# A change to a kernel

A Trainium2 kernel in raw Bass. Each change is traced through the code before it is run; then its result is given, and at the end why.

## The inputs

From the reference program:

~~~python
D_MODEL = 1024
BATCH = 1
SEQ = 128
DEPTH = 4
DEC_BATCH = 1
DEC_SEQ = 256
PAST_LEN = 128
GRID_W = 64
N_MIXERS = 3
N_GMLP_LAYERS = (DEPTH + 2) // 3
N_SSD_LAYERS = (DEPTH + 1) // 3
N_HGRN_LAYERS = DEPTH // 3
ALPHA = (2.0 * DEPTH) ** 0.25
BETA = (8.0 * DEPTH) ** -0.25
LN_EPS = 1e-5
GMLP_CHUNK = 128
GMLP_WIDTH = 2 * D_MODEL
GMLP_GROUPS = 8
GMLP_GROUP_DIM = GMLP_WIDTH // GMLP_GROUPS
SSD_INNER = 2 * D_MODEL
SSD_HEADDIM = 64
SSD_HEADS = SSD_INNER // SSD_HEADDIM
SSD_GROUPS = 4
SSD_STATE = 128
SSD_CONV = 3
SSD_CHUNK = 128
SSD_CONV_DIM = SSD_INNER + 2 * SSD_GROUPS * SSD_STATE
SSD_IN_DIM = SSD_INNER + SSD_CONV_DIM + 2 * SSD_HEADS
HGRN_HEADS = 8
HGRN_KDIM = 128
HGRN_VDIM = D_MODEL // HGRN_HEADS
HGRN_KW = HGRN_HEADS * HGRN_KDIM
HGRN_VW = HGRN_HEADS * HGRN_VDIM
HGRN_CHUNK = 64
HGRN_IN_DIM = 3 * HGRN_KW + 2 * HGRN_VW
N_EXPERTS = 16
N_EXPERT_GROUPS = 4
EXPERTS_PER_GROUP = N_EXPERTS // N_EXPERT_GROUPS
TOP_K = 2
D_EXPERT = 256
~~~

The reference program's inputs, by name, type and shape:

~~~text
x_prompt: float32 [1, 128, 1024]
x_sample: float32 [1, 256, 1024]
state_ssd: float32 [1, 1, 2, 32, 64, 128]
state_hgrn: float32 [1, 1, 2, 8, 128, 128]
c: float32 [1, 1024]
c_ctx: float32 [1024]
w_mod: float32 [4, 1024, 6144]
b_mod: float32 [4, 6144]
ln_g: float32 [4, 2, 1024]
ln_b: float32 [4, 2, 1024]
gmlp_w_in: float32 [2, 1024, 4096]
gmlp_ln_g: float32 [2, 2048]
gmlp_ln_b: float32 [2, 2048]
gmlp_w_s: float32 [2, 8, 128, 128]
gmlp_b_s: float32 [2, 8, 128]
gmlp_w_out: float32 [2, 2048, 1024]
ssd_w_in: float32 [1, 1024, 5184]
ssd_conv_w: float32 [1, 3, 3072]
ssd_conv_b: float32 [1, 3072]
ssd_dt_bias: float32 [1, 2, 32]
ssd_a_log: float32 [1, 2, 32]
ssd_d_skip: float32 [1, 32]
ssd_norm_g: float32 [1, 2048]
ssd_w_out: float32 [1, 2048, 1024]
hgrn_w_in: float32 [1, 1024, 5120]
hgrn_lb_logits: float32 [4, 2, 1024]
hgrn_norm_g: float32 [1, 128]
hgrn_w_out: float32 [1, 1024, 1024]
moe_w_router: float32 [1024, 16]
moe_b_router: float32 [16]
moe_w_gu: float32 [4, 16, 1024, 512]
moe_w_down: float32 [4, 16, 256, 1024]
~~~

## The kernel

This version passes the check below. Parts that the changes do not touch are left out, as marked.

~~~python
import math
from contextlib import ExitStack
import concourse.bass as bass
import numpy as np
from concourse import mybir
F32 = mybir.dt.float32
F32R = mybir.dt.float32r
U32 = mybir.dt.uint32
I32 = mybir.dt.int32
BF16 = mybir.dt.bfloat16
ALU = mybir.AluOpType
ACT = mybir.ActivationFunctionType
AX = mybir.AxisListType
P = 128
# ... lines 15 to 18 left out
NT = T // P
# ... lines 20 to 24 left out
NE, NG, EG = 16, 4, 4
DE = 256
SH, SP_, SG_, SN = 32, 64, 4, 128
SI = SH * SP_
# ... lines 29 to 34 stand in the diff
RING = 8
SPL = 4
MODC = 6 * D // 256
MOD_GROUP = MODC // 6
# ... lines 39 to 55 left out
def moe_order(l):
    mods, order = moe_mods(l), []
    for s in range(STEPS):
        order += [("A", s), ("B", s)] + ([("M", mods[s])] if s in mods else []) + ([("D", s - 1)] if s else [])
# ... lines 60 to 96 left out
    slots, fills, before, held, count, narrow, i = [], [], [], {}, [0] * RING, 0, 0
# ... lines 98 to 117 left out
    def link(self, ins):
        self.n += 1
        ins.then_inc(self.sem, 1)
        self.eng.wait_ge(self.sem, self.n)
def trunk(nc, A, O):
# ... lines 123 to 135 left out
    with ctx:
# ... lines 137 to 169 left out
        def ar(name, shape, dt=F32, kb=0.0):
            return at(name, shape, dt, AR + int(kb * KB))
# ... lines 172 to 222 left out
        xs = ar("xs", [P, 16, T], F32, 0)
        syh = ar("syh", [P, 16, T], F32R, 24)
        syl = ar("syl", [P, 16, T], F32R, 48)
# ... lines 226 to 234 stand in the diff
        dend = ar("dend", [P, NT, 64], F32, 76.25)
        edec = ar("edec", [P, NT, 64], F32, 77)
        ea = ar("ea", [P, 64], F32, 77.75)
        se = [ar("se0", [P, 2, 4, P], F32, 78), ar("se1", [P, 2, 4, P], F32, 67.5)]
        sce = [ar("sce0", [P, 2, 4, P], F32, 82), yr("sce1", [P, 2, 4, P], F32, 8)]
        swt = ar("swt", [P, 4, P], F32, 86)
# ... lines 241 to 250 left out
        dtw = ar("dtw", [P, 6, NT * 64], F32, 82)
# ... lines 252 to 274 left out
        ps = ctx.enter_context(nc.psum_tensor("ps", [P, 8, 512], F32))
        def bank(b):
            return ps[:, b, 0:T]
        raw_in = [sem(f"raw_in{i}") for i in range(RING)]
        hst_out = [sem(f"hst_out{d}") for d in range(2)]
        names = """cols_in x_in consts_set hi_ready lo_ready sub_done w_sub wq_ready mac_step pe_mod_used mod_row mod_summed mod_read cond_ready
            h32_ready hh_ready hl_ready y_ready mean_done diff_ready sq_ready sq_added var_done std_ready norm_ready x_ready
            v_evac v_norm u_evac rows_done rows_read mix_done a_ready s32_ready sh_ready sl_ready gmlp_in
# ... lines 283 to 291 stand in the diff
            hms_done hstd rr_ready bc_done g_evac hg_act gated hon_ready hoh_ready hol_ready hmask_set conv_pad st_out edec_ready lb_act lb_vec""".split()
        S = {n: sem(n) for n in names}
        block = ctx.enter_context(nc.Block())
        def c_(name, i, n=1):
            return cols[:, COL[name] + i:COL[name] + i + n]
        @block.sync
        def _(sp):
            def load(c, src):
                p = held_before[c]
                if p is None:
                    if slot_of[c] >= RAW:
                        sp.wait_ge(S["sub_done"], nth[2 * c])
                elif chunk_rows[p] > 0:
                    sp.wait_ge(S["sub_done"], nth[2 * p] + 2)
                elif chunk_rows[p] == -2:
                    sp.wait_ge(S["pe_mod_used"], pe_mod_at.index(p) + 1)
                elif chunk_rows[p] == 0:
                    sp.wait_ge(S["mac_step"], 4 * (mod_at.index(p) + 1))
                else:
                    sp.wait_ge(S["moe_used"], used[p])
                fill(c, src)
            def fill(c, src):
                dst = ring[:, slot_of[c], :].rearrange("p (k n) -> p k n", k=src.shape[1])
                sp.dma_start(dst, src).then_inc(raw_in[slot_of[c]], 16)
# ... lines 316 to 328 left out
            sp.dma_start(cols[:, :], A["cols"]).then_inc(S["cols_in"], 16)
            mview = [A["w_mod"][l].rearrange("(q k p) (g n) -> g q p k n", p=P, k=2, n=D) for l in range(DEPTH)]
            for j in range(START_MODS):
                load_mod(0, j // 2 + MOD_GROUP * (j % 2))
                if j == 3:
                    sp.dma_start(x[:, :, :], A["x_t"]).then_inc(S["x_in"], 16)
                    sp.dma_start(h32[:, :, 0:LS], A["pos_t"]).then_inc(S["x_in"], 16)
                    sp.dma_start(ident[:, :], A["masks"][:, 0:P]).then_inc(S["x_in"], 16)
                    sp.dma_start(le0[:, :], A["masks"][:, P:2 * P]).then_inc(S["const_in"], 16)
                    sp.dma_start(wrt[:, :, :], A["w_router"].rearrange("(k p) e -> p k e", p=P)).then_inc(S["router_in"], 16)
            for l in range(DEPTH):
                kind = ("gmlp", "ssd", "hgrn")[l % 3]
                if kind == "gmlp":
                    g = l // 3
                    win = v8(A["gmlp_w_in"][g])
                    if l:
                        for c in range(EARLY):
                            load(places[l, "v"][c], win[8 + c])
                        sp.wait_ge(S["hl_ready"], 8 * (l + 1))
                    sp.dma_start(gws[:, :, :], A["gmlp_ws"][g]).then_inc(S["gmlp_in"], 16)
                    sp.dma_start(gbs[:, :, :], A["gmlp_bs"][g:g + 1, :].partition_broadcast(P)).then_inc(S["gmlp_in"], 16)
# ... lines 350 to 354 left out
                    run_out(l, v16(A["gmlp_w_out"][g]))
                elif kind == "ssd":
                    w = A["ssd_w_in"][0]
                    run((l, "dt"), 0, 1, v8(w[:, SSD_IN - 256:SSD_IN]))
                    wx = v8(w[:, SI:2 * SI + 2 * SG_ * SN])
# ... lines 360 to 366 stand in the diff
                    for g in range(SG_):
                        if g:
                            sp.wait_ge(S["y_read"], 6 * g)
                        else:
                            sp.wait_ge(S["acs_done"], 2)
                        sp.dma_start(s0[:, :, :], A["s_ssd"][:, :, g * 512:(g + 1) * 512].rearrange("d n c -> n d c")).then_inc(S["s0_in"], 16)
                        if g in (1, 2):
                            run((l, "z"), 2 * g + 2, 2 * g + 4, z)
                    run_out(l, v16(A["ssd_w_out"][0]))
                else:
                    w = v8(A["hgrn_w_in"][0])
                    run((l, "q"), 0, EARLY, w)
                    sp.wait_ge(S["hl_ready"], 8 * (l + 1))
                    sp.dma_start(lvl[:, :, :], A["levels"]).then_inc(S["hgrn_in"], 16)
                    sp.dma_start(hs0[:, :, :, :], A["s_hgrn"]).then_inc(S["hgrn_in"], 16)
# ... lines 382 to 388 left out
                    run_out(l, v8(A["hgrn_w_out"][0]))
                gu_ = A["moe_w_gu"][l].rearrange("e (c k p) n -> e c p k n", p=P, c=2)
                dn = A["moe_w_down"][l].rearrange("e (k p) n -> e p k n", p=P)
                first = {}
                for what, j in moe_order(l):
# ... lines 394 to 397 left out
                    if w >= NG and not first:
                        sp.wait_ge(S["gid_ready"], l + 1)
                        for i in range(NW - NG):
                            first[NG + i] = sp.value_load(gidx[0:1, i:i + 1], min_val=0, max_val=NE - EG)
                    one = slice(w * EG + e, w * EG + e + 1) if w < NG else bass.ds(first[w] + e, 1)
                    load(places[l, what][j], dn[one][0] if what == "D" else gu_[one][0][int(what == "B")])
            sp.wait_ge(S["x_ready"], 8 * (2 * DEPTH + 1))
            sp.dma_start(O["y_t"], x[:, :, :]).then_inc(S["out_done"], 16)
            sp.wait_ge(S["out_done"], 16)
            sp.wait_ge(S["st_out"], 16 * 2 * SG_)
            for d in range(2):
                sp.wait_ge(hst_out[d], 16 * HH)
# ... lines 410 to 422 left out
        def act_ssd(act, l, feed):
            for j in range(24):
                s = sb((l, "xs"), j)
                if j == 0:
                    feed(sb((l, "dt")) + 3)
                    act.wait_ge(S["dt_vec"], 1)
                    act.activation(dtw[:, 2, :], dtw[:, 1, :], ACT.Exp).then_inc(S["dt_act"], 1)
# ... lines 430 to 435 stand in the diff
                                   ACT.Exp).then_inc(S["dt_act"], 1)
                    act.wait_ge(S["conv_pad"], 1)
                feed(s + 3)
                act.wait_ge(S["sub_done"], nth[s] + 1)
                if j >= 2:
                    act.wait_ge(S["conv_ready"], j - 1)
                act.activation(stg[:, j % 2, 1:LC + 1], ps[:, j % 4, 0:LC], ACT.Copy)
                act.activation(stg[:, j % 2, LC + 3:T + 3], ps[:, j % 4, LC:T], ACT.Copy).then_inc(S["stage_ready"], 1)
# ... lines 444 to 449 left out
            for n in range(15):
                act.wait_ge(S["xpose_done"], n + 1)
                t, g = divmod(n, 5)
# ... lines 453 to 460 stand in the diff
                    act.wait_ge(S["stout_read"], 2 * g + d + 1)
                    act.dma_start(O["n_ssd"][d][:, g * 512:(g + 1) * 512],
# ... lines 463 to 470 stand in the diff
                        elif u % 6 == 3:
                            act.wait_ge(S["st_done"], 4 * g + 4)
                        else:
                            act.wait_ge(S["ydone"], u - 1)
                        act.activation(sce[u % 2][:, :, :, :].rearrange("p d r n -> p d (r n)"),
                                       ps[:, 2 * (u % 2):2 * (u % 2) + 2, :], ACT.Exp).then_inc(S["ce_exp"], 1)
# ... lines 477 to 481 left out
            for j in range(17):
                if j % 2 == 0 and j < 8:
                    feed(sb((l, "z"), SCAN_Z + j // 2) + 3)
                if j % 2 == 0 and 2 <= j < 10:
# ... lines 486 to 489 left out
                    act.activation(szt[:, f % 2, :], bank(f % 4), ACT.Silu).then_inc(S["z_act"], 1)
                if j:
# ... lines 492 to 496 left out
                    act.activation(syh[:, j - 1, :], sgy[:, (j - 1) % 2, :], ACT.Copy).then_inc(S["syh_ready"], 1)
            feed(sb((l, "out")) + 3)
            act.wait_ge(S["rms_done"], 16)
            act.activation(srr[:, :], bank(6), ACT.Sqrt, bias=eps[:, 0:1], scale=0.5).then_inc(S["rms_std"], 1)
            for m in range(8):
                feed(sb((l, "out"), 2 * m + 2) + 3)
        def pool_ssd(pool, l, feed):
            pool.memset(stg[:, :, :], 0.0).then_inc(S["conv_pad"], 1)
            feed(sb((l, "z")) + 3)
            for u in range(24):
                if (u % 6) // 2:
                    t, g = (u % 6) // 2, u // 6
                    n = sum(1 for v in range(u) if (v % 6) // 2)
                    pool.wait_ge(S["ce_exp"], n + 1)
                    e = sce[u % 2][:, :, :, :].rearrange("p d r n -> p (d r) n")
                    pool.tensor_tensor(e, e,
                                       bc[:, 4 + g, toks(t)].unsqueeze(1).to_broadcast([P, 8, P]), ALU.mult).then_inc(S["ce_ready"], 1)
                if z_of(u) is not None:
                    feed(sb((l, "z"), z_of(u)) + 3)
            for j in range(16):
                feed(sb((l, "z"), min(SCAN_Z + j // 2, 15)) + 3)
                pool.wait_ge(S["syh_ready"], j + 1)
                pool.tensor_tensor(syl[:, j, :], sgy[:, j % 2, :], syh[:, j, :].bitcast(F32), ALU.subtract).then_inc(S["syl_ready"], 1)
        def pe_ssd(pe, l, claim, release, full, by_token, out_tiles, product, row_blocks, full_block):
            s = sb((l, "dt"))
            pe.wait_ge(S["lo_ready"], nth[s] + 2)
            claim(4, "dt_vec", 1)
# ... lines 524 to 532 left out
            for j in range(2):
                pe.wait_ge(S["lo_ready"], nth[sb((l, "xs"), j)] + 1)
                claim(j, "stage_ready", j + 1)
                first.append((j, full_block(sb((l, "xs"), j), bank(j)), 1))
            row_blocks(l, *first)
            for j in range(24):
                s = sb((l, "xs"), j)
                pe.wait_ge(S["lo_ready"], nth[s] + 1)
                if j >= 2:
                    claim(j % 4, "stage_ready", j + 1)
# ... lines 543 to 549 stand in the diff
                        for d in range(2):
                            c = t * 64 + d * 32
                            ins = pe.matmul(ps[:, 4, c:c + 32], tri[:, d, :], dta[:, t, d * 32:(d + 1) * 32], start=True, stop=True)
                    ins.then_inc(S["acs_done"], 1)
                    pe.matmul(ps[:, 5, 0:NT * 64], ones[:, :], dta[:, :, :].rearrange("p t h -> p (t h)"), start=True,
                              stop=True).then_inc(S["acs_done"], 1)
            pe.wait_ge(S["dt_act"], 5)
# ... lines 557 to 563 left out
                ins.then_inc(S["xpose_done"], 1)
            pe.wait_ge(S["xbc_ready"], 24)
            def seg(u):
                t, h0 = (u % 6) // 2, (u // 6) * 8 + (u % 2) * 4
# ... lines 568 to 574 stand in the diff
                    for r in range(4):
                        ins = pe.matmul(ps[:, 2 * (u % 2) + d, r * P:(r + 1) * P],
                                        dta[:, t, d * 32 + h0 + r:d * 32 + h0 + r + 1].to_broadcast([P, P]), tri[:, d, :],
                                        start=True, stop=True)
                ins.then_inc(S["seg_done"], 1)
            def z_half(f, part):
# ... lines 581 to 584 left out
                for k in range(4 * part, 4 * part + 4):
                    w = slice(k * P, (k + 1) * P)
                    ins = product(bank(4 + f % 2), whi[:, nth[s] % SPL, w], wlo[:, nth[s] % SPL, w], hh[:, k, :], hl[:, k, :],
# ... lines 588 to 590 left out
            for g in range(SG_):
                claim(6 + g % 2, "cb_read", g + 1)
                if g:
                    pe.wait_ge(S["w_ready"], 6 * g)
                for t in range(NT):
                    ins = pe.matmul(ps[:, 6 + g % 2, toks(t)], bc[:, g, toks(t)], bc[:, 4 + g, toks(t)], start=True, stop=True)
                ins.then_inc(S["cb_done"], 1)
                for j, (t, d) in enumerate(STATES):
                    pe.wait_ge(S["xdd_ready"], 4 * g + j + 1)
                    if j < 2:
                        claim(4 + j, "stout_read", 2 * g + j + 1)
                    else:
                        claim(2 + j, "s1_ready", 2 * g + j - 1)
                    pe.matmul(ps[:, 4 + j % 2, :], bt[:, t, g * SN:(g + 1) * SN], xdd[:, j % 2, :], start=True,
                              stop=True).then_inc(S["st_done"], 1)
# ... lines 606 to 608 left out
                for u in range(6 * g, 6 * g + 6):
# ... lines 610 to 614 left out
                    pe.wait_ge(S["cb_read"], g + 1)
                    pe.wait_ge(S["w_ready"], u + 1)
                    if t:
                        n = sum(1 for v in range(u) if (v % 6) // 2)
                        pe.wait_ge(S["ce_ready"], n + 1)
                        pe.wait_ge(S["s1_ready"], 2 * g + 2)
                    claim(6 + u % 2, "y_read", u + 1)
                    for r in range(4):
                        o = ps[64 * (r % 2):64 * (r % 2) + 64, 6 + u % 2, (r // 2) * P:(r // 2 + 1) * P]
                        hc = slice((4 * q + r) * SP_, (4 * q + r + 1) * SP_)
                        ins = pe.matmul(o, xt[:, t, g * 512 + hc.start:g * 512 + hc.stop], swt[:, r, :], start=True, stop=(t == 0))
# ... lines 626 to 628 left out
                    ins.then_inc(S["ydone"], 1)
                    if z_of(u) is not None:
                        z_half(z_of(u), 1)
            for b in range(4):
                release[b] = (S["w_ready"], 24)
            def squares(j):
                pe.wait_ge(S["gsq_ready"], j + 1)
                pe.matmul(bank(6), mean_d[:, :], ssq[:, j % 2, :], start=(j == 0),
                          stop=(j == 15)).then_inc(S["rms_done"], 1)
            claim(6, "rms_std", 1)
            for j in range(16):
                if j % 2 == 0 and j < 8:
# ... lines 641 to 644 left out
                    full(s, bank(f % 4), hh, hl)
# ... lines 646 to 650 left out
        def dve_ssd(dve, l, link, start_residual, residual, out_chunk_mods, mod_take):
            w3 = lambda n: dtw[:, n, :].rearrange("p (t h) -> p t h", t=NT)
            dve.wait_ge(S["sub_done"], nth[sb((l, "dt"))] + 2)
            link(dve.tensor_tensor(w3(0), ps[:, 4, 0:NT * 64].rearrange("p (t h) -> p t h", t=NT),
                                   c_("dtb", 0, 64).unsqueeze(1).to_broadcast([P, NT, 64]), ALU.add))
            link(dve.tensor_scalar(dtw[:, 1, :], dtw[:, 0, :], -1.0, None, ALU.mult))
            dve.tensor_tensor(dtw[:, 1, :], dtw[:, 1, :], dtw[:, 0, :], ALU.min).then_inc(S["dt_vec"], 1)
            dve.wait_ge(S["dt_act"], 1)
            dve.tensor_scalar(dtw[:, 3, :], dtw[:, 2, :], 1.0, None, ALU.add).then_inc(S["dt_vec"], 1)
            dve.wait_ge(S["dt_vec"], 2)
            link(dve.tensor_scalar(dtw[:, 5, :], dtw[:, 3, :], -1.0, None, ALU.add))
            link(dve.tensor_tensor(dtw[:, 5, :], dtw[:, 2, :], dtw[:, 5, :], ALU.subtract))
            link(dve.reciprocal(dtw[:, 1, :], dtw[:, 3, :]))
            link(dve.tensor_tensor(dtw[:, 5, :], dtw[:, 5, :], dtw[:, 1, :], ALU.mult))
# ... lines 665 to 670 stand in the diff
            dve.wait_ge(S["acs_done"], 2)
# ... lines 672 to 677 stand in the diff
                dve.wait_ge(S["stage_ready"], j + 1)
                if j >= 2:
                    dve.wait_ge(S["xbc_ready"], j - 1)
                a, n = ctm[:, j % 2, 0:T + 2], T + 2
                link(dve.tensor_scalar(a, stg[:, j % 2, 0:n], c_("convw", j), c_("convb", j), ALU.mult, ALU.add))
                link(dve.scalar_tensor_tensor(out=a, in0=stg[:, j % 2, 1:n + 1], scalar=c_("convw", 24 + j), in1=a, op0=ALU.mult, op1=ALU.add))
                dve.scalar_tensor_tensor(out=a, in0=stg[:, j % 2, 2:n + 2], scalar=c_("convw", 48 + j), in1=a, op0=ALU.mult,
# ... lines 685 to 701 stand in the diff
                for i in range(2):
                    f = 4 * g + 2 * q + i
                    ins = dve.scalar_tensor_tensor(out=xs[:, f, toks(t)], in0=xs[:, f, toks(t)], scalar=c_("dskip", f),
                                                   in1=ps[:, 6 + u % 2, i * P:(i + 1) * P], op0=ALU.mult, op1=ALU.add)
                ins.then_inc(S["y_read"], 1)
            dve.wait_ge(S["xpose_read"], 15)
            for g in range(SG_):
                if g:
                    y_out(6 * g - 1)
                for j, (t, d) in enumerate(STATES):
                    if 4 * g + j >= 2:
                        dve.wait_ge(S["st_done"], 4 * g + j - 1)
                    dve.tensor_tensor(by_head(xdd[:, j % 2, :]), by_head(xt[:, t, g * 512:(g + 1) * 512]), heads(dend, t, d, g),
                                      ALU.mult).then_inc(S["xdd_ready"], 1)
                dve.wait_ge(S["s0_in"], 16 * (g + 1))
                for j in (2, 3):
                    t, d = STATES[j]
# ... lines 719 to 744 stand in the diff
                        f = z_pair(u)
                        dve.wait_ge(S["z_act"], f + 2)
                        dve.wait_ge(S["y_read"], 6 * g)
                        dve.tensor_tensor(xs[:, f:f + 2, :], xs[:, f:f + 2, :], ps[:, 4:6, 0:T], ALU.mult).then_inc(S["gz_ready"], 2)
            y_out(23)
            dve.wait_ge(S["y_read"], 24)
# ... lines 751 to 763 left out
            for m in range(KD):
                out_chunk_mods(l, m, 1)
                dve.wait_ge(S["sub_done"], nth[sb((l, "out"), 2 * m + 1)] + 1)
                link(dve.tensor_tensor(sout[:, m % 2, :], bank(m % 4), srr[:, :], ALU.mult))
# ... lines 768 to 770 left out
        def act_hgrn(act, l, feed):
            feed(sb((l, "q")) + 3)
            act.wait_ge(S["lb_vec"], 1)
            act.activation(lbt2[:, 0:64], lbt2[:, 0:64], ACT.Exp).then_inc(S["lb_act"], 1)
            for j in range(8):
# ... lines 776 to 778 left out
                act.activation(hq[:, j, :], bank(j % 4), ACT.Copy).then_inc(S["q_evac"], 1)
            for j in range(16):
# ... lines 781 to 783 left out
                act.activation(hk[:, j // 8, j % 8, :], bank(j % 4), ACT.Sigmoid).then_inc(S["f_act"], 1)
            for c in range(4):
# ... lines 786 to 788 left out
                for t in range(NT):
                    ins = act.activation(hv[:, t, c * 256:(c + 1) * 256], ps[:, 3 * (c % 2) + t, 0:256], ACT.Copy)
                ins.then_inc(S["vi_evac"], 1)
                if c < 2:
                    act.wait_ge(S["k_ready"], 8 * (c + 1))
                    act.activation(hf[:, c, :, :], hf[:, c, :, :], ACT.Ln).then_inc(S["f_ln"], 1)
            feed(sb((l, "g")) + 3)
            def head_over(h):
                act.wait_ge(S["o_done"], h + 1)
                act.activation(hq[:, h, :], bank(2), ACT.Copy)
                act.activation(hk[:, 1, h, :], bank(2), ACT.Square).then_inc(S["o_read"], 1)
            def key_decay(h, i):
# ... lines 801 to 805 left out
                act.activation(hkh[:, n % 2, :], hf[:, d, h, toks(t)], ACT.Exp, scale=-1.0,
                               bias=hf[:, d, h, last:last + 1]).then_inc(S["kh_exp"], 1)
            def state_decay(h):
                for j in (2, 3):
# ... lines 810 to 813 left out
                    act.activation(hed[:, d:d + 1], hf[:, d, h, last:last + 1], ACT.Exp).then_inc(S["edec_ready"], 1)
            def state_out(h, j):
# ... lines 816 to 818 left out
                act.activation(hsto[j][:, :], ps[:, 6 + j, 0:P], ACT.Copy).then_inc(S["stout_read"], 1)
                act.wait_ge(S["stout_read"], 2 * SG_ + 2 * h + j + 1)
# ... lines 821 to 825 left out
            for h in range(HH):
                more = h + 1 < HH
                for j in range(LEVELS):
# ... lines 829 to 832 left out
                    act.activation(uw[:, :, :], uw[:, :, :], ACT.Exp).then_inc(S["u_exp"], 1)
                    if j == 0:
                        if h:
                            act.wait_ge(S["sub_done"], nth[sb((l, "g"), h - 1)] + 1)
                            act.activation(hf[:, 0, h - 1, :], bank(GATE_BANK), ACT.Copy).then_inc(S["g_evac"], 1)
# ... lines 838 to 840 left out
                    if j == 2:
                        if h:
                            head_over(h - 1)
                        act.activation(hqe[:, :, :], hf[:, :, h, LC:T], ACT.Exp).then_inc(S["qe_exp"], 1)
# ... lines 845 to 852 left out
            act.activation(hrt[:, :, :], ps[:, 2, SUM_COL:SUM_COL + NT * HH].rearrange("p (t h) -> p t h", h=HH), ACT.Sqrt, bias=eps[:, 0:1],
                           scale=1.0 / P).then_inc(S["hstd"], 1)
            act.wait_ge(S["sub_done"], nth[sb((l, "g"), HH - 1)] + 1)
            act.activation(hf[:, 0, HH - 1, :], bank(GATE_BANK), ACT.Silu).then_inc(S["hg_act"], 1)
            for d in range(2):
                act.wait_ge(hst_out[d], 16 * HH)
            for j in range(HH):
                act.wait_ge(S["hon_ready"], j + 1)
                act.activation(hoh[:, j, :], hon[:, j % 2, :], ACT.Copy).then_inc(S["hoh_ready"], 1)
# ... lines 862 to 878 left out
        def border(h, j, rev=False):
# ... lines 880 to 882 left out
            return a.unsqueeze(3).to_broadcast([P, T // (2 << j), 2, 1 << j])
# ... lines 884 to 887 left out
        def pool_hgrn(pool, l, feed):
# ... lines 889 to 894 left out
            def decay(n):
# ... lines 896 to 900 left out
                pool.tensor_tensor(out, crossed(h, j), border(h, j, True), ALU.subtract).then_inc(S["w_sub"], 1)
            decay(0)
            for n in range(LEVELS * HH):
# ... lines 904 to 909 left out
                if j == 4:
                    pool.wait_ge(S["qe_exp"], h + 1)
                    pool.tensor_tensor(hqe[:, :, :], hqe[:, :, :], hq[:, h, LC:T].unsqueeze(1).to_broadcast([P, 2, LS]),
# ... lines 913 to 915 left out
            for j in range(8):
                pool.wait_ge(S["hoh_ready"], j + 1)
                pool.tensor_tensor(hol[:, j, :], hon[:, j % 2, :], hoh[:, j, :].bitcast(F32), ALU.subtract).then_inc(S["hol_ready"], 1)
        def pe_hgrn(pe, l, claim, release, full, by_token, out_tiles, mod_sum, product, row_blocks, full_block):
            first = []
            for part, n, name in (("q", 8, "q_evac"), ("f", 16, "f_act")):
                for j in range(n):
# ... lines 923 to 925 left out
                    if part == "q" and j < 4:
                        first.append((max(0, j - 1), full_block(s, bank(j)), 1))
# ... lines 928 to 969 left out
            def state(h, i):
                n, (t, d) = 4 * h + i, STATES[i]
                pe.wait_ge(S["khT_read"], n + 1)
                if i >= 2:
                    pe.wait_ge(S["stout_read"], 2 * SG_ + 2 * h + i - 1)
# ... lines 975 to 1033 left out
        def dve_hgrn(dve, l, link, start_residual, residual, out_chunk_mods, mod_take, mod_chunk):
# ... lines 1035 to 1085 left out
            def produce(g):
                h, j = divmod(g, HL)
                if j:
# ... lines 1089 to 1091 left out
                    dve.tensor_tensor(out, border(h, j - 1), paired(hf_flat, h, j - 1), ALU.subtract).then_inc(S["u_sub"], 1)
# ... lines 1093 to 1178 left out
        def _(act):
            fed = [0]
            def high(n):
                s0 = order_of[n]
                split_waits(act, n)
                act.activation(split_sub(whi, s0), raw_sub(s0), ACT.Copy).then_inc(S["hi_ready"], 1)
# ... lines 1185 to 1189 left out
            def layer_norm(q, last=False):
# ... lines 1191 to 1194 left out
                act.activation(std[:, :], bank(5), ACT.Sqrt, bias=eps[:, 0:1]).then_inc(S["std_ready"], 1)
# ... lines 1196 to 1198 left out
                for k in range(KD):
                    act.wait_ge(S["norm_ready"], 8 * q + k + 1)
                    act.activation(x[:, k, :], y[:, k, :], ACT.Identity, scale=c_("lng", (2 * l + w) * 8 + k),
                                   bias=c_("lnb", (2 * l + w) * 8 + k)).then_inc(S["x_ready"], 1)
                    if w and not last:
                        act.wait_ge(S["h32_ready"], 8 * (q + 1) + k + 1)
                        act.activation(hh[:, k, :], h32[:, k, :], ACT.Copy).then_inc(S["hh_ready"], 1)
            def gmlp(l):
# ... lines 1207 to 1214 left out
                for t in range(NT):
                    act.wait_ge(S["gstat_done"], 3 * u + t + 1)
                    act.activation(grs[:, t, 0:1], gmv[:, t, 1:2], ACT.Sqrt, bias=eps[:, 0:1]).then_inc(S["gstd_done"], 1)
                def product_high(j):
                    act.wait_ge(S["s32_ready"], 16 * u + j + 1)
                    act.activation(gsh[:, j, :], gs32[:, j % 2, :], ACT.Copy).then_inc(S["sh_ready"], 1)
                for j in range(16):
# ... lines 1222 to 1226 left out
                    act.activation(gu[:, j % 4, :], bank(j % 4), ACT.Gelu).then_inc(S["u_evac"], 1)
# ... lines 1228 to 1234 left out
            def experts(l):
                n0 = STEPS * l
                def tokens_high(i):
                    act.wait_ge(S["tok_done"], 6 * l + i + 1)
                    act.activation(thi[:, i % NT, (i // NT) * 512:(i // NT) * 512 + 512], ps[:, i % 4, :], ACT.Copy).then_inc(S["thi_ready"], 1)
                def hidden_over(s):
# ... lines 1241 to 1243 left out
                    act.activation(hidt[:, s % 2, :, :].rearrange("p a n -> p (a n)"), ps[:, 2, (s % 2) * DE:(s % 2 + 1) * DE],
                                   ACT.Copy).then_inc(S["hidt_ready"], 1)
                def window_high(w):
                    act.wait_ge(S["moe_used"], used[places[l, "D"][EG * w + EG - 1]])
                    for h in range(2):
                        act.activation(ohi[:, w, 512 * h:512 * h + 512], ps[:, OUT_BANKS[w % 2][h], :], ACT.Copy).then_inc(S["ohi_ready"], 1)
# ... lines 1250 to 1253 left out
                for k in range(KD):
                    act.wait_ge(S["gather_done"], 16 * l + 2 * k + 1)
                    act.activation(xg[:, 0:NG, k, :], ps[:, 2 * (k % 2), :].rearrange("p (w n) -> p w n", n=P), ACT.Copy).then_inc(S["xg_ready"], 1)
                    act.wait_ge(S["gather_done"], 16 * l + 2 * k + 2)
                    act.activation(xg[:, NG:NW, k, :], ps[:, 2 * (k % 2) + 1, 0:(NW - NG) * P].rearrange("p (w n) -> p w n", n=P),
                                   ACT.Copy).then_inc(S["xg_ready"], 1)
# ... lines 1260 to 1277 left out
            for k in range(KD):
                act.wait_ge(S["h32_ready"], k + 1)
                act.activation(hh[:, k, :], h32[:, k, :], ACT.Copy).then_inc(S["hh_ready"], 1)
# ... lines 1281 to 1288 left out
                feed(sb((l, "A")) + 3)
# ... lines 1290 to 1294 left out
        def _(pool):
            fed = [0]
            def low(n):
                s0 = order_of[n]
                pool.wait_ge(S["hi_ready"], n + 1)
                pool.tensor_tensor(split_sub(wlo, s0), raw_sub(s0), split_sub(whi, s0).bitcast(F32),
                                   ALU.subtract).then_inc(S["lo_ready"], 1)
# ... lines 1302 to 1306 left out
            def hidden_low(n):
                for k in range(KD):
                    pool.wait_ge(S["hh_ready"], 8 * n + k + 1)
                    pool.tensor_tensor(hl[:, k, :], h32[:, k, :], hh[:, k, :].bitcast(F32),
                                       ALU.subtract).then_inc(S["hl_ready"], 1)
            def gmlp(l):
                u = l // 3
                for j in range(16):
                    feed(min(sb((l, "u"), j) + 6, sb((l, "u"), 15) + 3))
                    pool.wait_ge(S["sh_ready"], 16 * u + j + 1)
                    pool.tensor_tensor(gsl[:, j, :], gs32[:, j % 2, :], gsh[:, j, :].bitcast(F32),
                                       ALU.subtract).then_inc(S["sl_ready"], 1)
# ... lines 1319 to 1334 left out
            pool.tensor_tensor(below[:, :], le0[:, :], ident[:, :], ALU.subtract).then_inc(S["below_set"], 1)
# ... lines 1336 to 1342 left out
                feed(sb((l, "A")) + 3)
# ... lines 1344 to 1348 left out
        def _(pe):
# ... lines 1350 to 1497 left out
            def experts(l):
# ... lines 1499 to 1549 left out
                pe.matmul(bank(6), ones[:, :], dslot[:, :, :].rearrange("p t n -> p (t n)"), start=True, stop=True).then_inc(S["srow_done"], 1)
# ... lines 1551 to 1629 left out
        def _(dve):
# ... lines 1631 to 1651 left out
            def mod_take(group):
                l, g = divmod(group, 6)
                dve.wait_ge(S["mod_summed"], group + 1)
                dve.tensor_tensor(mods[:, l % 2, 8 * g:8 * g + 8, :], ps[:, 7, 0:16].rearrange("p (j c) -> p j c", c=2),
                                  c_("bmod", 48 * l + 8 * g, 8).unsqueeze(2).to_broadcast([P, 8, 2]), ALU.add).then_inc(S["mod_read"], 1)
# ... lines 1657 to 1674 left out
            def layer_norm(q, last=False):
# ... lines 1676 to 1679 left out
                for j in range(4):
                    dve.tensor_tensor(y[:, 2 * j:2 * j + 2, :], y[:, 2 * j:2 * j + 2, :],
                                      bank(6).unsqueeze(1).to_broadcast([P, 2, T]), ALU.subtract).then_inc(S["diff_ready"], 1)
# ... lines 1683 to 1705 left out
            def gmlp(l):
# ... lines 1707 to 1712 left out
                for t in range(NT):
# ... lines 1714 to 1717 left out
                    dve.bn_aggr(gmv[:, t, :], gst[:, t, :, :]).then_inc(S["gstat_done"], 1)
                for t in range(NT):
                    dve.wait_ge(S["gstd_done"], 3 * u + t + 1)
# ... lines 1721 to 1751 left out
            def route(l):
# ... lines 1753 to 1796 left out
                dve.tensor_tensor(dslot[:, :, :], ident[:, :].unsqueeze(1).to_broadcast([P, NT, P]),
                                  slot[:, :].unsqueeze(2).to_broadcast([P, NT, P]), ALU.mult).then_inc(S["dslot_ready"], 1)
# ... lines 1799 to 1817 left out
                dve.tensor_tensor(cw8[:, :, EG:2 * EG], sv(6), cw8[:, :, 0:EG].bitcast(F32), ALU.subtract).then_inc(S["cw_ready"], 1)
            def tokens_low(l, i):
                dve.wait_ge(S["thi_ready"], 2 * NT * l + i + 1)
                a = slice((i // NT) * 512, (i // NT) * 512 + 512)
                dve.tensor_tensor(tlo[:, i % NT, a], ps[:, i % 4, :], thi[:, i % NT, a].bitcast(F32), ALU.subtract).then_inc(S["tlo_ready"], 1)
            def experts(l):
# ... lines 1824 to 1830 left out
                dve.tensor_copy(srow[:, :], bank(6)).then_inc(S["srow_ready"], 1)
                dve.wait_ge(S["cws_ready"], l + 1)
                def window_low(w):
                    for h in range(2):
                        dve.wait_ge(S["ohi_ready"], 2 * (NW * l + w) + h + 1)
                        dve.tensor_tensor(olo[:, w, 512 * h:512 * h + 512], ps[:, OUT_BANKS[w % 2][h], :],
                                          ohi[:, w, 512 * h:512 * h + 512].bitcast(F32), ALU.subtract).then_inc(S["olo_ready"], 1)
# ... lines 1838 to 1890 left out
def masks():
# ... lines 1892 to 1894 left out
    lim = lambda m: np.where(m > 0, 0.0, -BIG).astype(np.float32)
# ... lines 1896 to 1908 left out
    ar, ac = r[:, None] * freq[None, :], col[:, None] * freq[None, :]
    pos = np.concatenate([np.sin(ar), np.cos(ar), np.sin(ac), np.cos(ac)], -1).astype(np.float32)
    return np.ascontiguousarray(pos.T.reshape(KD, P, LS).transpose(1, 0, 2))
def kernel(**inputs):
# ... lines 1913 to 1941 left out
    A = {k: nc.dram_tensor(k, a.shape, mybir.dt.from_np(a.dtype), kind="ExternalInput").ap() for k, a in arrays.items()}
# ... lines 1943 to 1951 left out
~~~

## The check

Each version is built for the chip and then run in the instruction-level simulator with its race detector on. The run must end, and the outputs must be finite and agree with the reference within bounds. A version can fail by a data race, a semaphore race, a deadlock, NaN or inf, wrong values, a read of memory that it has not written, or a refusal by the build. The simulator fills memory that was never written with NaN and refuses most reads of bytes that still belong to an earlier tile. The race detector takes semaphore waits and drains, with what follows from them, as order. Queue order serves between TensorE's matmuls and transposes, except in the row-tile case below; on another engine it does not order a compute instruction's write after an earlier compute instruction's read, whatever the distance. It also counts as data races, when nothing orders them, two engines on one PSUM bank and 32-partition quadrant, reads included; two matmuls from different row tiles of one tiling mode into one bank and quadrant; and two Pool instructions in which different Q7 cores both read or both write the same 16 partitions, the cores being counted from each operand's start partition. A wait on an engine's compute instruction covers its earlier compute instructions. Most reads of SBUF or PSUM bytes last written under another tensor's name are refused, padding included.

## Change 1, to the kernel above

~~~diff
--- before.py
+++ after.py
@@ -29,6 +29,8 @@
 SSD_IN = 2 * SI + 2 * SG_ * SN + 2 * SH
 HH = 8
 LEVELS = 7
+TINY = 1e-37
+HUGE = 3e38
 BIG = 1e30
 SUB = 1024
 RAW = 4
@@ -226,9 +228,8 @@
         bc = ar("bc", [P, 8, T], F32, 24)
         xt = ar("xt", [P, NT, SI], F32, 36)
         bt = ar("bt", [P, NT, 4 * SN], F32, 60)
-        cb = ar("cb", [P, NT, P], F32, 66)
-        tri = ar("tri", [P, 2, P], F32, 72)
-        lim = ar("lim", [P, 2, P], F32, 73)
+        cb = [ar("cb0", [P, NT, P], F32, 66), ar("cb1", [P, NT, P], F32, 72.5)]
+        tri = ar("tri", [P, 2, P], F32, 71.5)
         dt = ar("dt", [P, NT, 64], F32, 74)
         dta = ar("dta", [P, NT, 64], F32, 74.75)
         acs = ar("acs", [P, NT, 64], F32, 75.5)
@@ -283,9 +284,9 @@
             router_in router_done route_ready const_in below_set iota_ready tok_done thi_ready tlo_ready
             group_ready rank_done slot_ready spread_ready gid_ready cw_ready cws_done cws_ready dslot_ready srow_done srow_ready
             gather_done xg_ready moe_used sg_ready hid_ready hidt_done hidt_ready ohi_ready olo_ready back_ready moe_done
-            dve_step out_done ssd_in gstat_done gstd_done dt_act dt_vec acs_done
+            dve_step out_done ssd_in gstat_done gstd_done dt_act dt_vec dt_ln bias_ready acs_done
             stage_ready conv_ready xbc_ready xpose_done xpose_read cb_done cb_read s0_in
-            xdd_ready st_done s1_ready stout_read seg_done seg_ready exp_ready ce_exp ce_ready w_ready ydone y_read
+            xdd_ready st_done s1_ready stout_read seg_done exp_ready ce_exp ce_ready w_ready ydone y_read
             z_act gz_ready gy_ready gsq_ready syh_ready syl_ready rms_done rms_std
             hgrn_in q_evac f_act k_ready f_ln scan_ready vi_evac u_sub u_exp uw_ready lv_done lv_read
             kh_exp kh_ready khT_done khT_read hst_done hs1_ready qe_exp qe_ready o_done o_read
@@ -360,7 +361,6 @@
                     run((l, "xs"), 0, EARLY - 1, wx)
                     sp.wait_ge(S["hl_ready"], 8 * (l + 1))
                     sp.dma_start(tri[:, :, :], A["masks"][:, P:3 * P]).then_inc(S["ssd_in"], 16)
-                    sp.dma_start(lim[:, :, :], A["masks"][:, 3 * P:5 * P]).then_inc(S["ssd_in"], 16)
                     run((l, "xs"), EARLY - 1, 12, wx)
                     z = v8(w[:, 0:SI])
                     run((l, "z"), 0, 4, z)
@@ -430,6 +430,8 @@
                     act.activation(ea[:, :], c_("alog", 0, 64), ACT.Exp).then_inc(S["dt_act"], 1)
                     act.wait_ge(S["dt_vec"], 2)
                     act.activation(dtw[:, 4, :], dtw[:, 3, :], ACT.Ln).then_inc(S["dt_act"], 1)
+                    act.wait_ge(S["dt_vec"], 3)
+                    act.activation(dtw[:, 1, :], dtw[:, 5, :], ACT.Ln).then_inc(S["dt_ln"], 1)
                     act.wait_ge(S["dt_vec"], 4)
                     act.activation(dend[:, :, :], dend[:, :, :], ACT.Exp).then_inc(S["dt_act"], 1)
                     act.activation(edec[:, :, :], ps[:, 5, 0:NT * 64].rearrange("p (t h) -> p t h", t=NT),
@@ -453,8 +455,6 @@
                 dst = xt[:, t, g * 512:(g + 1) * 512] if g < 4 else bt[:, t, :]
                 act.activation(dst, ps[:, 4 + n % 4, :], ACT.Copy).then_inc(S["xpose_read"], 1)
             for g in range(SG_):
-                act.wait_ge(S["cb_done"], g + 1)
-                act.activation(cb[:, :, :].rearrange("p t n -> p (t n)"), bank(6 + g % 2), ACT.Copy).then_inc(S["cb_read"], 1)
                 for d in range(2):
                     act.wait_ge(S["st_done"], 4 * g + d + 1)
                     act.activation(sce[0][:, d, :, :].rearrange("p a b -> p (a b)"), ps[:, 4 + d, :], ACT.Copy).then_inc(S["stout_read"], 1)
@@ -463,8 +463,17 @@
                                   sce[0][:, d, :, :].rearrange("p a b -> p (a b)")).then_inc(S["st_out"], 16)
                 for u in range(6 * g, 6 * g + 6):
                     t = (u % 6) // 2
-                    act.wait_ge(S["seg_ready"], u + 1)
-                    act.activation(se[u % 2][:, :, :, :], se[u % 2][:, :, :, :], ACT.Exp).then_inc(S["exp_ready"], 1)
+                    act.wait_ge(S["seg_done"], u + 1)
+                    if u == 0:
+                        act.wait_ge(S["bias_ready"], 1)
+                    if u >= 2:
+                        act.wait_ge(S["w_ready"], u - 1)
+                    for d in range(2):
+                        for r in range(4):
+                            h = d * 32 + g * 8 + (u % 2) * 4 + r
+                            ins = act.activation(se[u % 2][:, d, r, :], ps[:, 2 * (u % 2) + d, r * P:(r + 1) * P], ACT.Exp,
+                                                 bias=acs[:, t, h:h + 1])
+                    ins.then_inc(S["exp_ready"], 1)
                     if t:
                         if u % 6 == 2:
                             act.wait_ge(S["st_out"], 32 * (g + 1))
@@ -543,7 +552,7 @@
                     full(s, bank(j % 4), hh, hl)
                 if j == 1:
                     pe.wait_ge(S["dt_vec"], 3)
-                    pe.wait_ge(S["ssd_in"], 32)
+                    pe.wait_ge(S["ssd_in"], 16)
                     claim(5, "dt_act", 5)
                     claim(4, "dt_vec", 4)
                     for t in range(NT):
@@ -568,7 +577,7 @@
                 if u < 2:
                     claim(2 * u, "w_ready", 0); claim(2 * u + 1, "w_ready", 0)
                 else:
-                    pe.wait_ge(S["seg_ready"], u - 1)
+                    pe.wait_ge(S["exp_ready"], u - 1)
                     if ((u - 2) % 6) // 2:
                         pe.wait_ge(S["ce_exp"], sum(1 for v in range(u - 1) if (v % 6) // 2))
                 for d in range(2):
@@ -665,6 +674,7 @@
             dve.wait_ge(S["dt_act"], 3)
             link(dve.tensor_tensor(dtw[:, 5, :], dtw[:, 5, :], dtw[:, 4, :], ALU.add))
             link(dve.scalar_tensor_tensor(out=dt[:, :, :], in0=w3(0), scalar=0.0, in1=w3(5), op0=ALU.max, op1=ALU.add))
+            link(dve.tensor_scalar(w3(5), dt[:, :, :], TINY, None, ALU.max))
             dve.scalar_tensor_tensor(out=dta[:, :, :], in0=dt[:, :, :], scalar=-1.0,
                                      in1=ea[:, :].unsqueeze(1).to_broadcast([P, NT, 64]), op0=ALU.mult,
                                      op1=ALU.mult).then_inc(S["dt_vec"], 1)
@@ -672,6 +682,8 @@
             link(dve.tensor_copy(acs[:, :, :].rearrange("p t h -> p (t h)"), ps[:, 4, 0:NT * 64]))
             dve.tensor_tensor(dend[:, :, :].rearrange("p t h -> p (t h)"), ps[:, 5, 0:NT * 64],
                               acs[:, :, :].rearrange("p t h -> p (t h)"), ALU.subtract).then_inc(S["dt_vec"], 1)
+            dve.wait_ge(S["dt_ln"], 1)
+            dve.tensor_tensor(acs[:, :, :], w3(1), acs[:, :, :], ALU.subtract).then_inc(S["bias_ready"], 1)
             dve.wait_ge(S["dt_act"], 4)
             link(dve.tensor_tensor(dend[:, :, :], dend[:, :, :], dt[:, :, :], ALU.mult))
             for j in range(24):
@@ -685,17 +697,6 @@
                                          op1=ALU.add).then_inc(S["conv_ready"], 1)
             heads = lambda a, t, d, g: a[:, t, d * 32 + 8 * g:d * 32 + 8 * g + 8].unsqueeze(2).to_broadcast([P, 8, SP_])
             by_head = lambda a: a.rearrange("p (h w) -> p h w", w=SP_)
-            def segment(u):
-                t, h0 = (u % 6) // 2, (u // 6) * 8 + (u % 2) * 4
-                dve.wait_ge(S["seg_done"], u + 1)
-                if u >= 2:
-                    dve.wait_ge(S["w_ready"], u - 1)
-                for d in range(2):
-                    for r in range(4):
-                        ins = dve.scalar_tensor_tensor(out=se[u % 2][:, d, r, :], in0=ps[:, 2 * (u % 2) + d, r * P:(r + 1) * P],
-                                                       scalar=acs[:, t, d * 32 + h0 + r:d * 32 + h0 + r + 1], in1=lim[:, d, :],
-                                                       op0=ALU.subtract, op1=ALU.min)
-                ins.then_inc(S["seg_ready"], 1)
             def y_out(u):
                 t, g, q = (u % 6) // 2, u // 6, u % 2
                 dve.wait_ge(S["ydone"], u + 1)
@@ -719,26 +720,23 @@
                     link(dve.tensor_tensor(by_head(s1[:, d, :]), by_head(s0[:, d, :]), heads(edec, t, d, g), ALU.mult))
                     dve.wait_ge(S["st_done"], 4 * g + j + 1)
                     dve.tensor_tensor(s1[:, d, :], s1[:, d, :], ps[:, 4 + j % 2, :], ALU.add).then_inc(S["s1_ready"], 1)
-                if g == 0:
-                    segment(0)
+                dve.wait_ge(S["cb_done"], g + 1)
+                for d in range(2):
+                    ins = dve.tensor_tensor(cb[d][:, :, :], bank(6 + g % 2).rearrange("p (t n) -> p t n", t=NT),
+                                            tri[:, d, :].unsqueeze(1).to_broadcast([P, NT, P]), ALU.mult)
+                ins.then_inc(S["cb_read"], 1)
                 for u in range(6 * g, 6 * g + 6):
-                    t, h0 = (u % 6) // 2, g * 8 + (u % 2) * 4
-                    if u + 1 < 24:
-                        segment(u + 1)
+                    t = (u % 6) // 2
                     dve.wait_ge(S["exp_ready"], u + 1)
+                    dve.wait_ge(S["cb_read"], g + 1)
                     e = se[u % 2]
-                    for r in range(4):
-                        ins = dve.tensor_scalar(e[:, 1, r, :], e[:, 1, r, :], dt[:, t, 32 + h0 + r:33 + h0 + r], None, ALU.mult)
+                    for d in range(2):
+                        ins = dve.scalar_tensor_tensor(out=e[:, d, :, :], in0=e[:, d, :, :], scalar=HUGE,
+                                                       in1=cb[d][:, t, :].unsqueeze(1).to_broadcast([P, 4, P]), op0=ALU.min, op1=ALU.mult)
                     link(ins)
-                    for r in range(4):
-                        ins = dve.scalar_tensor_tensor(out=e[:, 0, r, :], in0=e[:, 0, r, :], scalar=dt[:, t, h0 + r:h0 + r + 1],
-                                                       in1=e[:, 1, r, :], op0=ALU.mult, op1=ALU.add)
-                    link(ins)
-                    dve.wait_ge(S["cb_read"], g + 1)
                     if u:
                         dve.wait_ge(S["ydone"], u)
-                    dve.tensor_tensor(swt[:, :, :], e[:, 0, :, :], cb[:, t, :].unsqueeze(1).to_broadcast([P, 4, P]),
-                                      ALU.mult).then_inc(S["w_ready"], 1)
+                    dve.tensor_tensor(swt[:, :, :], e[:, 0, :, :], e[:, 1, :, :], ALU.add).then_inc(S["w_ready"], 1)
                     if u % 6:
                         y_out(u - 1)
                     if z_pair(u) is not None:
~~~

### Trace

1. Hunks in order.
 - Constants `TINY = 1e-37` and `HUGE = 3e38` are added.
 - `cb` becomes two tensors, at 66 and 72.5. `tri` moves from 72 to 71.5 and `lim` disappears.
 - Semaphores `dt_ln` and `bias_ready` are added; `seg_ready` is dropped.
 - Sync loses the `lim` DMA.
 - ScalarE gains an Ln from `dtw[:, 5, :]` into `dtw[:, 1, :]`. It loses the `cb` copy, and takes eight Exp per `u` straight from PSUM with bias `acs`.
 - TensorE waits `ssd_in` 16 instead of 32, and `exp_ready` instead of `seg_ready`.
 - VectorE writes `max(dt, TINY)` into `w3(5)`, rewrites `acs` in place, loses `segment`, makes the masked `cb` pair, and clamps, multiplies and adds for `swt`.

2. Space. `cb0` takes 3·128·4 = 1536 bytes, 66 to 67.5. `se1` takes 4096 bytes, 67.5 to 71.5. `tri` takes 1024 bytes, 71.5 to 72.5. `cb1` runs 72.5 to 74, and `dt` starts at 74. These do not collide. `syl` runs 48 to 72, so its slice 15 (70.5 to 72) now shares 0.5 KiB with `tri`. Could Pool write it while `tri` is still read? Slice 15 waits `syh_ready` 16, far behind `w_ready` 24, and that follows the last segment matmul and VectorE's last mask product. It is ordered. The placements of `stg` and `ctm` are left out, so nothing can be said of overlap with them.

3. Removed DMA. `ssd_in` was raised twice before and is raised once now. The wait `pe.wait_ge(S["ssd_in"], 16)` matches one full completion. VectorE reads `tri` only after `cb_done` 1, which comes from TensorE after that wait, so the load is covered transitively.

4. The `dt` preamble on VectorE. `link(dve.scalar_tensor_tensor(out=dt...))` completes, then the `TINY` maximum goes into `w3(5)` and is linked too. The `dta` instruction then raises `dt_vec` to 3. ScalarE runs `act.wait_ge(S["dt_vec"], 3)` and takes the Ln into `dtw[:, 1, :]`. The earlier VectorE reader of that row, the multiply with the reciprocal, was linked before. The Ln of 1e-37 is about -85, which is finite. `dt_act` keeps its order of 1 to 5 because the new Ln has its own semaphore. No fault here.

5. The `acs` rewrite. In queue order VectorE does:
 - `link(dve.tensor_copy(acs..., ps[:, 4, ...]))`, complete before the next instruction.
 - `dve.tensor_tensor(dend..., ps[:, 5, ...], acs..., ALU.subtract).then_inc(S["dt_vec"], 1)`, which reads all of `acs` and raises `dt_vec` to 4, with no link.
 - `dve.wait_ge(S["dt_ln"], 1)`.
 - `dve.tensor_tensor(acs[:, :, :], w3(1), acs[:, :, :], ALU.subtract)`, which writes all of `acs`.
 Does the `dt_ln` wait imply that the `dend` instruction has finished? ScalarE raises `dt_ln` after `dt_vec` 3, which is the `dta` instruction. Its `act.wait_ge(S["dt_vec"], 4)` stands after the Ln in its queue, so `dt_ln` can be 1 while `dt_vec` is still 3. The last `link` wait belongs to the `tensor_copy`, ahead of the `dend` read.

6. Does anything else order that pair? The `dt_act` 4 wait, which does follow `dt_vec` 4, stands after the rewrite of `acs`. No drain is printed. The pair is a read of bytes 75.5 to 76.25 followed by a write of the same 768 bytes on VectorE. Under the check, queue order outside TensorE does not order a compute instruction's write after an earlier compute instruction's read. The Trainium skill's VectorE page describes a pipeline flush but says it is not a data-visibility fence, so it supplies no semaphore edge either. The older in-place reuse of `dtw[:, 1, :]` by the reciprocal differs: `dve.wait_ge(S["dt_vec"], 2)` there covers the instruction with `dt_vec` 1 that read it. This suspicion stays open as a race.

7. Exp units. For `u` = 0 ScalarE waits `seg_done` 1 and `bias_ready` 1. For `u` = 2 it waits `w_ready` 1, which follows VectorE's last read of `se0`. For `u` = 23 it waits `w_ready` 22. TensorE at `u` = 2 waits `exp_ready` 1 before rewriting banks 0 and 1, and for `u` = 23 it waits `exp_ready` 22; the `ce_exp` wait remains for the second read. VectorE no longer touches these banks. The bias is a `[P, 1]` operand, a legal ScalarE form.

8. Masked `cb`. At `g` = 0 VectorE waits `cb_done` 1, reads bank 6 twice and raises `cb_read` once, on the second write. Its own `cb_read` wait at `g + 1` covers both writes before use. At `g` = 1 it rewrites `cb` after the last `link(ins)` of group 0, so those reads are finished. At `g` = 3 the bank is 7 and the value 4. TensorE raises `cb_done` before the state products and needs `cb_read` only before its `y` matmuls, so placing the product after `s1` makes no printed cycle.

9. Weights. Two `scalar_tensor_tensor` instructions work on `e[:, 0]` and `e[:, 1]`; the link on the second covers both. The add into `swt` waits `ydone` `u` after the first trip. An Exp on the masked side can overflow to inf in `se`. The `min` with 3e38 makes it finite and the zero of `tri` makes it 0. Whether such an intermediate inf is itself reported is not settled by the printed lines, and it would come after the `acs` rewrite. On the kept side `exp(seg - acs + ln dt)` equals the decay times `dt`, and the sum over directions matches the old weight.

10. Weighing. The unordered read and write of `acs` stands in straight-line code and its missing edge does not depend on a schedule. It also precedes every Exp unit. The possible intermediate inf ranks second, and the unseen placements third. The forecast is a data race on `acs` between VectorE's `dend` subtraction and its in-place bias subtraction.

Verdict before the run: it fails with a data race (chance of passing: 14 in 100).

### Result

The version produced NaN or inf.

~~~text
NonfiniteError: dt.float32@ps_set+256:[[4096, 128], [1, 128]]_acted has 636 nonfinite elements, 3.8818359375%
~~~

## Trying a fix

Step 9 found this inf. `ps_set+256` is bank 0, `r` = 2, `d` = 0 of an even `u`; `_acted` is its Exp output, and 636 of 16384 elements give 3.88 percent. `HUGE` clamps too late, so the exponent itself must be bounded, leaving PSUM intact for `sce`.

~~~diff
--- before.py
+++ after.py
@@ -31,5 +31,5 @@
 LEVELS = 7
 TINY = 1e-37
-HUGE = 3e38
+SHIFT = 8.0
 BIG = 1e30
 SUB = 1024
@@ -285,5 +285,5 @@
             group_ready rank_done slot_ready spread_ready gid_ready cw_ready cws_done cws_ready dslot_ready srow_done srow_ready
             gather_done xg_ready moe_used sg_ready hid_ready hidt_done hidt_ready ohi_ready olo_ready back_ready moe_done
-            dve_step out_done ssd_in gstat_done gstd_done dt_act dt_vec dt_ln bias_ready acs_done
+            dve_step out_done ssd_in gstat_done gstd_done dt_act dt_vec dt_ln bias_ready seg_ready acs_done
             stage_ready conv_ready xbc_ready xpose_done xpose_read cb_done cb_read s0_in
             xdd_ready st_done s1_ready stout_read seg_done exp_ready ce_exp ce_ready w_ready ydone y_read
@@ -472,7 +472,9 @@
                         for r in range(4):
                             h = d * 32 + g * 8 + (u % 2) * 4 + r
-                            ins = act.activation(se[u % 2][:, d, r, :], ps[:, 2 * (u % 2) + d, r * P:(r + 1) * P], ACT.Exp,
-                                                 bias=acs[:, t, h:h + 1])
-                    ins.then_inc(S["exp_ready"], 1)
+                            ins = act.activation(se[u % 2][:, d, r, :], ps[:, 2 * (u % 2) + d, r * P:(r + 1) * P], ACT.Relu,
+                                                 bias=acs[:, t, h:h + 1], scale=-1.0)
+                    ins.then_inc(S["seg_ready"], 1)
+                    act.wait_ge(S["seg_ready"], u + 1)
+                    act.activation(se[u % 2][:, :, :, :], se[u % 2][:, :, :, :], ACT.Exp, scale=-1.0).then_inc(S["exp_ready"], 1)
                     if t:
                         if u % 6 == 2:
@@ -684,5 +686,7 @@
                               acs[:, :, :].rearrange("p t h -> p (t h)"), ALU.subtract).then_inc(S["dt_vec"], 1)
             dve.wait_ge(S["dt_ln"], 1)
-            dve.tensor_tensor(acs[:, :, :], w3(1), acs[:, :, :], ALU.subtract).then_inc(S["bias_ready"], 1)
+            dve.wait_ge(S["dt_vec"], 4)
+            dve.scalar_tensor_tensor(out=acs[:, :, :], in0=acs[:, :, :], scalar=SHIFT, in1=w3(1), op0=ALU.add,
+                                     op1=ALU.subtract).then_inc(S["bias_ready"], 1)
             dve.wait_ge(S["dt_act"], 4)
             link(dve.tensor_tensor(dend[:, :, :], dend[:, :, :], dt[:, :, :], ALU.mult))
@@ -732,6 +736,6 @@
                     e = se[u % 2]
                     for d in range(2):
-                        ins = dve.scalar_tensor_tensor(out=e[:, d, :, :], in0=e[:, d, :, :], scalar=HUGE,
-                                                       in1=cb[d][:, t, :].unsqueeze(1).to_broadcast([P, 4, P]), op0=ALU.min, op1=ALU.mult)
+                        ins = dve.scalar_tensor_tensor(out=e[:, d, :, :], in0=e[:, d, :, :], scalar=math.exp(SHIFT),
+                                                       in1=cb[d][:, t, :].unsqueeze(1).to_broadcast([P, 4, P]), op0=ALU.mult, op1=ALU.mult)
                     link(ins)
                     if u:
~~~

Relu holds 8 minus the exponent at or above 0, so Exp gives at most 1; VectorE restores the factor `math.exp(SHIFT)`. Kept weights match while `dt` stays below 2980. `seg_ready` orders Relu before Exp, and the `dt_vec` 4 wait closes the `acs` pair of step 6. Left over are one more semaphore, rounding near 8 and the unseen placements of `stg` and `ctm`. A pass is likelier than not. Chance of passing: 80 in 100.

The patched version passed the check.

The run confirms the patch as a whole; it was not run on a chip. It cures the overflow, since Exp's argument no longer rises above 0. No run tested the `dt_vec` 4 wait or the bound alone. It gives up Exp straight from PSUM: each `u` gains a ScalarE pass over `se` and a wait between the two. Kept exponents above 8 would be cut. The `sce` Exp has no bias and needs no bound.

## Why change 1 failed

The check lists NaN or inf as a failure, and the run shows that this reaches the Exp's own output, before any later instruction mends it. Before the change `segment` took the minimum with `lim` ahead of Exp, so the masked side never reached it.

By the code's arithmetic a chip would turn inf into 3e38 and then 0, leaving finite weights, so for this failure likely only the checker objects (not run).

The trace in hindsight. Step 9 met the cause: "Whether such an intermediate inf is itself reported is not settled by the printed lines". The result settles it. No numbers were put into the masked side, and step 10 ranked it second.

Steps 5 and 6 found that `dt_ln` covers only `dt_vec` 3, while the `dend` subtraction may still be reading `acs`. No printed line supplies the missing edge. What was wrong was forecasting it as the reported failure: the rewrite precedes every Exp unit, and the run reached an Exp with no race report on the pair. The patched version keeps the rewrite but puts a wait for `dt_vec` 4 before it, so its pass does not show whether the detector would have reported the pair.

To carry over. When a mask is moved from before an Exp to after it, evaluate the exponent on the masked side: under this check an inf fails at the Exp's own output, even where a later min and a zero factor would remove it.
